# A change to a kernel

A Trainium2 kernel in Tile. Each change is traced through the code before it is run; then its result is given, and at the end why.

## The inputs

From the reference program:

~~~python
D_MODEL = 1024
BATCH = 1
SEQ = 1024
DEPTH = 2
N_MIXERS = 2
N_A_LAYERS = (DEPTH + 1) // 2
N_B_LAYERS = DEPTH // 2
HGRN_EXPAND = 128
HGRN_HEADS = D_MODEL // HGRN_EXPAND
HGRN_HEAD_K = HGRN_EXPAND
HGRN_HEAD_V = D_MODEL // HGRN_HEADS
HGRN_CHUNK = 32
CONV_WIDTH = 31
D_FF = 4 * D_MODEL
DEEPNORM_ALPHA = (2.0 * DEPTH) ** 0.25
DEEPNORM_BETA = (8.0 * DEPTH) ** -0.25
LN_EPS = 1e-5
RMS_EPS = 1e-6
GATE_EPS = 1e-6
kernel_name = "hgrn2_conformer_interleaved_deepnorm"
_drawn_inputs = setup_inputs
def setup_inputs(seed: int = 0) -> dict:
    key = jax.random.key(seed)
    ks = jax.random.split(key, 20)
    D, F, K = D_MODEL, D_FF, CONV_WIDTH
    beta = DEEPNORM_BETA
    def nrm(k, shape, scale):
        return jax.random.normal(k, shape, jnp.float32) * scale
    x = nrm(ks[0], (BATCH, SEQ, D), 1.0)
    ln_mix_g = 1.0 + nrm(ks[1], (DEPTH, D), 0.02)
    ln_mix_b = nrm(ks[2], (DEPTH, D), 0.02)
    ln_ffn_g = 1.0 + nrm(ks[3], (DEPTH, D), 0.02)
    ln_ffn_b = nrm(ks[4], (DEPTH, D), 0.02)
    ffn_w1 = nrm(ks[5], (DEPTH, D, F), D ** -0.5 * beta)
    ffn_w2 = nrm(ks[6], (DEPTH, F, D), F ** -0.5 * beta)
    col_scale = jnp.concatenate([jnp.ones((2 * D,), jnp.float32), jnp.full((D,), beta, jnp.float32),
                                 jnp.ones((D,), jnp.float32)])
    a_w_in = nrm(ks[7], (N_A_LAYERS, D, 4 * D), D ** -0.5) * col_scale
    a_lb_logits = nrm(ks[8], (N_A_LAYERS, D), 0.5)
    a_norm_g = 1.0 + nrm(ks[9], (N_A_LAYERS, D), 0.02)
    a_w_out = nrm(ks[10], (N_A_LAYERS, D, D), D ** -0.5 * beta)
    b_w_pw1 = nrm(ks[11], (N_B_LAYERS, D, 2 * D), D ** -0.5)
    b_b_pw1 = nrm(ks[12], (N_B_LAYERS, 2 * D), 0.02)
    b_w_dw = nrm(ks[13], (N_B_LAYERS, K, D), K ** -0.5)
    b_b_dw = nrm(ks[14], (N_B_LAYERS, D), 0.02)
    b_ln_g = 1.0 + nrm(ks[15], (N_B_LAYERS, D), 0.02)
    b_ln_b = nrm(ks[16], (N_B_LAYERS, D), 0.02)
    b_w_pw2 = nrm(ks[17], (N_B_LAYERS, D, D), D ** -0.5 * beta)
    b_b_pw2 = nrm(ks[18], (N_B_LAYERS, D), 0.02)
    return {"x": x, "ln_mix_g": ln_mix_g, "ln_mix_b": ln_mix_b, "ln_ffn_g": ln_ffn_g, "ln_ffn_b": ln_ffn_b,
            "ffn_w1": ffn_w1, "ffn_w2": ffn_w2,
            "a_w_in": a_w_in, "a_lb_logits": a_lb_logits, "a_norm_g": a_norm_g, "a_w_out": a_w_out,
            "b_w_pw1": b_w_pw1, "b_b_pw1": b_b_pw1, "b_w_dw": b_w_dw, "b_b_dw": b_b_dw,
            "b_ln_g": b_ln_g, "b_ln_b": b_ln_b, "b_w_pw2": b_w_pw2, "b_b_pw2": b_b_pw2}
def setup_inputs(seed=0):
    import zlib
    import numpy as np
    out = dict(_drawn_inputs(seed))
    spreads = {}
    factors = {'a_norm_g': 8.0,
     'b_b_pw1': 8.0,
     'b_b_dw': 7.133,
     'b_ln_g': 8.0,
     'b_ln_b': 8.0,
     'b_b_pw2': 4.16}
    for name, (base, spread) in spreads.items():
        noise = np.random.default_rng([zlib.crc32(name.encode()), seed]).standard_normal(out[name].shape)
        drawn = base * np.exp(spread * noise) if base else spread * noise
        out[name] = __import__('jax').numpy.asarray(drawn.astype(out[name].dtype))
    for name, factor in factors.items():
        out[name] = (out[name] * factor).astype(out[name].dtype)
    return out
~~~

## The kernel

This version passes the check below. Parts that the changes do not touch are left out, as marked.

~~~python
from contextlib import ExitStack
from math import prod
import concourse.bass as bass
import concourse.tile as tile
from concourse import mybir
from concourse.masks import make_identity
F32 = mybir.dt.float32
F32R = mybir.dt.float32r
I32 = mybir.dt.int32
AF = mybir.ActivationFunctionType
ALU = mybir.AluOpType
PSUM = bass.MemoryType.PSUM
# ... lines 13 to 15 left out
KB = D // P
H = 8
HT = 512
NTB = HT // P
# ... lines 20 to 22 left out
NEAR = 2
ALPHA = 4.0 ** 0.25
# ... lines 25 to 38 left out
        self.views, self.at = list(views), 0
# ... lines 40 to 42 left out
class Slots:
    def __init__(self, nc, vector, slots, raws=None, spare=None, rate=0, when=()):
        self.nc, self.vector, self.slots, self.raws = nc, vector, slots, raws
        self.queue, self.todo, self.behind = [], [], []
        self.spare, self.rate, self.when, self.made = spare, rate, when, 0
    def plan(self, aps):
        self.todo.extend(aps)
    def split(self, slot, raw, c=slice(None)):
        self.nc.scalar.copy(out=slot[:, 0, c], in_=raw[:, c])
        self.vector.tensor_tensor(out=slot[:, 1, c], in0=raw[:, c], in1=slot[:, 0, c].bitcast(F32), op=ALU.subtract)
    def load(self, pieces=1):
        src, slot = self.todo.pop(0), self.slots()
        self.queue.append(slot)
        if isinstance(src, tuple):
            for i in range(2):
                self.nc.sync.dma_start(out=slot[:, i].bitcast(F32), in_=src[i])
            yield
            return
        raw = self.raws() if self.raws else slot[:, 1].bitcast(F32)
        if self.behind:
            self.nc.gpsimd.tensor_copy(out=raw[:, :1], in_=self.behind.pop())
        step = 1024 // pieces
        for i in range(pieces):
            c = slice(i * step, (i + 1) * step)
            self.nc.sync.dma_start(out=raw[:, c], in_=src[:, c])
            self.split(slot, raw, c)
            yield
        self.count(slot)
    def count(self, slot):
        if self.spare:
            self.made += 1
            if self.made in self.when and self.made * self.rate // 8 > (self.made - 1) * self.rate // 8:
                self.spare(slot[:, 1, :1].bitcast(F32))
    def ahead(self, n):
        while self.todo and len(self.queue) < n:
            for _ in self.load():
                pass
    def take(self, n=1):
        self.ahead(n)
        got, self.queue = self.queue[:n], self.queue[n:]
        return got
class Forms(Slots):
    def __init__(self, nc, vector, slots, raws, sums, spare=None, rate=0, when=()):
        super().__init__(nc, vector, slots, raws, spare, rate, when)
        self.sums = sums
    def form(self, raw):
        slot = self.slots()
        self.split(slot, raw)
        self.queue.append(slot)
# ... lines 92 to 98 stand in the diff
        for ap in aps:
            a.append(self.raws())
            self.nc.sync.dma_start(out=a[-1], in_=ap)
        for x in a[skip:2]:
            self.form(x)
            yield
        s1 = self.add(a[2], a[3])
        s2 = self.add(s1, a[0])
        self.form(s2)
        yield
        self.form(s1)
        yield
        s2 = self.add(s2, a[1], s2)
        self.form(self.add(a[0], a[2], a[2]))
        yield
        self.form(s2)
        yield
        self.form(a[3])
        yield
    def ahead(self, n):
        while self.todo and len(self.queue) < n:
            units = self.todo[0]
            if isinstance(units[0], tuple):
                units = self.todo[0] = [self.unit(*u) for u in units]
            if all([next(u, units) is None for u in units]):
                continue
            self.todo.pop(0)
class LateForms(Forms):
    turned = True
    def unit(self, aps):
        a = []
        for ap in aps:
            a.append(self.raws())
            self.nc.sync.dma_start(out=a[-1], in_=ap)
        self.add(a[0], a[2], a[0])
        s = self.add(a[0], a[3])
        first, self.turned = self.turned, False
        if first:
            self.form(self.add(a[1], s, a[1]))
            yield
        self.form(s)
        yield
        self.form(self.add(a[2], a[3], a[2]))
        yield
        if not first:
            self.form(self.add(a[1], s, a[1]))
# ... lines 145 to 159 left out
class Background:
    def __init__(self):
        self.jobs, self.pooled, self.chores = [], [], []
# ... lines 163 to 176 left out
        at = next(jobs[0], jobs)
# ... lines 178 to 184 left out
    def chore(self):
        if self.chores:
            self.chores.pop(0)()
    def done(self):
        while self.chores:
# ... lines 190 to 198 left out
def body(ctx, tc, d, out):
# ... lines 200 to 203 left out
    space = ctx.enter_context(tc.tile_pool(name="space", bufs=1)).ring(KBYTES * 1024)
# ... lines 205 to 207 left out
        at, top = int(kb * 1024), KBYTES * 1024
# ... lines 209 to 216 left out
    def ring(kbs, shape, name, dt=F32):
        return Ring([view(kb, shape, dt, name) for kb in kbs])
    def run(kb, n, size):
        return [kb + i * size for i in range(n)]
    def slots(kbs, name):
        return ring(kbs, (2, 1024), name, F32R)
    def raws(kbs, name="raw"):
        return ring(kbs, (1024,), name)
# ... lines 225 to 239 left out
    bg = Background()
    vector = Clocked(nc.vector, bg.dve, vector_cost)
    tensor = Clocked(nc.tensor, bg.pe, tensor_cost)
    pool = Clocked(nc.gpsimd, bg.pool, pool_cost)
# ... lines 244 to 248 left out
    def product(ps, parts, start=True):
# ... lines 250 to 254 left out
        bg.chore()
        bg.pump()
# ... lines 257 to 278 left out
    x00, x10, x01, x11, t6 = [view(kb, (4, HT), F32, "xr") for kb in run(112, 5, 8)]
    a0, a1, a2, a3, s5 = [view(kb, (2, 1024), F32, "vr") for kb in run(152, 5, 8)]
    vd = [[dram.tile([P, NTB, HT], F32, name=f"vd{m}{n}") for n in range(2)] for m in range(2)]
    ticks, waiting = [0], []
    def later(n, job):
        if n:
            waiting.append((ticks[0] + n, job))
        else:
            job()
# ... lines 288 to 294 left out
    def block_sums(name, layer, c, after=None, gap=0, adds=None):
        t = sums[name, layer, c] = dram.tile([4, P, 1024], F32, name=f"sum_{name}{layer}{c}")
        v, w = t.rearrange("a p n -> p a n"), d[name][layer, c].rearrange("a p n -> p a n")
        queue = nc.sync if after is not None else nc.gpsimd
        if adds is not None:
            def copies(rows, after):
                nc.sync.dma_start(out=t[0:4:2, rows.start, 0:1], in_=after)
                queue.dma_start(out=v[rows, 0:2], in_=w[rows, 0:4:2])
                queue.dma_start(out=v[rows, 2:4], in_=w[rows, 0:2])
            copies(slice(16, P), after)
            adds.append(lambda after: copies(slice(0, 16), after))
            adds.append(lambda after: nc.gpsimd.dma_start(out=v[:, 0:2], in_=w[:, 2:4], accum_op=ALU.add))
            for i in (2, 3):
                adds.append(lambda after, i=i: nc.gpsimd.dma_start(out=v[:, i], in_=v[:, i - 1], accum_op=ALU.add, max_dma_last_dim=4096))
            return
        if after is not None:
            nc.sync.dma_start(out=t[0:4:2, 0, 0:1], in_=after)
        queue.dma_start(out=v[:, 0:2], in_=w[:, 0:4:2])
        later(gap // 2, lambda: queue.dma_start(out=v[:, 2:4], in_=w[:, 0:2]))
# ... lines 314 to 316 left out
        for i, part in enumerate(parts):
            later((i + 1) * gap, part)
    to_sum = [(*of, c) for of in (("w2", 0), ("w2", 1)) for c in range(NFC)]
    def sum_set(of):
        name, layer, c = of
        t = sums[of] = dram.tile([4, P, 1024], F32, name=f"sum_{name}{layer}{c}")
        v, w = t.rearrange("a p n -> p a n"), d[name][layer, c].rearrange("a p n -> p a n")
        def copy(k):
            return lambda: nc.gpsimd.dma_start(out=v[:, 2 * k : 2 * k + 2], in_=w[:, 0 : 4 - 2 * k : 2 - k])
        def chained(i):
            return lambda: nc.gpsimd.dma_start(out=v[:, i], in_=v[:, i - 1], accum_op=ALU.add, max_dma_last_dim=4096)
        return [copy(0), copy(1), lambda: nc.gpsimd.dma_start(out=v[:, 0:2], in_=w[:, 2:4], accum_op=ALU.add), chained(2), chained(3)]
# ... lines 329 to 338 left out
    def sum_pieces(name, layer, c):
        t = sums[name, layer, c] = dram.tile([4, P, 1024], F32, name=f"sum_{name}{layer}{c}")
        v, w = t.rearrange("a p n -> p a n"), d[name][layer, c].rearrange("a p n -> p a n")
        def copy(i, q):
            def go(after):
                nc.sync.dma_start(out=t[i : i + 1, 0, 0:1], in_=after)
                nc.sync.dma_start(out=v[:, i], in_=w[:, q])
            return go
        def add(out, x, **kw):
            return lambda after: nc.gpsimd.dma_start(out=out, in_=x, accum_op=ALU.add, **kw)
        def chained(i):
            return add(v[:, i], v[:, i - 1], max_dma_last_dim=4096)
        return [copy(0, 0), copy(1, 2), add(v[:, 0:2], w[:, 2:4]), copy(2, 0), chained(2), copy(3, 1), chained(3)]
# ... lines 352 to 354 left out
    def cut(hi, lo, raw):
        nc.scalar.copy(out=hi, in_=raw)
        vector.tensor_tensor(out=lo, in0=raw, in1=hi.bitcast(F32), op=ALU.subtract)
    def form_x(i):
        XF[i] = view({1: 0, 2: 16, 6: 32, 5: 48, 7: 64, 3: 80, 4: 96}[i], (2, 4, HT), F32R, f"xf{i}")
    def form_v(i):
        at = {1: (80, 88), 2: (96, 104), 5: (192, 200), 6: (208, 80), 7: (192, 200), 3: (208, 184), 4: (192, 200)}[i]
# ... lines 362 to 381 left out
    def v_out(i, t):
        ps = banks[:, 4 + t] if i in (2, 5, 3) else banks[:, t]
        o = VO[{1: 1, 2: 1, 6: 6, 3: 6, 5: 5, 7: 5, 4: 4}[i]][t]
        if i in (1, 6, 5):
            nc.scalar.copy(out=o, in_=ps)
# ... lines 387 to 389 left out
        elif i == 7:
            vector.scalar_tensor_tensor(out=o, in0=o, scalar=-1.0, in1=ps, op0=ALU.mult, op1=ALU.subtract)
# ... lines 392 to 430 left out
    def diff(out, x, y, ks):
        for k in ks:
            vector.tensor_tensor(out=out[:, k], in0=x[:, k], in1=y[:, k], op=ALU.subtract)
    def minus(out, x, y, ks):
        for k in ks:
            vector.scalar_tensor_tensor(out=out[:, k], in0=x[:, k], scalar=-1.0, in1=y[:, k], op0=ALU.mult, op1=ALU.subtract)
# ... lines 437 to 458 left out
    def bounds():
        vector.tensor_tensor(out=sm[:, 0], in0=lg, in1=lg, op=ALU.subtract)
# ... lines 461 to 463 left out
        vector.tensor_tensor(out=lb, in0=sm[:, 3], in1=sm[:, 3], op=ALU.subtract)
# ... lines 465 to 475 left out
    free = [view(kb, wide_t, F32, "pr") for kb in run(112, 5, 2)]
# ... lines 477 to 484 left out
    def make_form(wait=1):
# ... lines 486 to 495 left out
        def low():
            vector.tensor_tensor(out=lo, in0=raw, in1=hi.bitcast(F32), op=ALU.subtract)
# ... lines 498 to 506 left out
        def high():
            nc.scalar.copy(out=hi, in_=raw)
            later(wait, low)
# ... lines 510 to 515 left out
    def cutout(t, at, dims):
        return bass.AP(tensor=t.tensor, offset=t.offset + at, ap=[t.ap[0], *dims])
    def load_values(i, at=None):
        h, half = divmod(i, 2)
        vts[i] = vs() if at is None else at
        nc.sync.dma_start(out=vts[i], in_=vd[h // 4][half][:, :, h % 4 * P : (h % 4 + 1) * P])
    def recurrence(h):
        B = qk[h]
        Q, K = B[:, 0], B[:, 1]
        n2 = 2 * HT
        F, T = p1("f"), p1("T")
        fours = F.rearrange("p (b s) -> p b s", s=4)
        totals = {4: fours[:, :, 3]}
        at = 0
        for n in (8, 16, 32, 64, 128):
            totals[n] = T[:, at : at + n2 // n]
            at += n2 // n
        def total(n):
            t = totals[n].rearrange("p (b s) -> p s b", s=2)
            mul(totals[2 * n], t[:, 0], t[:, 1])
        def scale(n):
            nb = n2 // (2 * n)
            o, step = cutout(Q, n, [[n2 - n, 2], [2 * n, nb], [1, n]]), 4 if n == 4 else 1
            mul(o, o, cutout(totals[n], 0, [[step, 2], [2 * step, nb], [0, n]]))
        def levels(i, a, b):
            for s in range(0, n2, 32):
                c, r = divmod(s, P)
                tensor.matmul(level_ps[r : r + 32, c, 32 * i : 32 * i + 32], a[:, s : s + 32], b[:, s : s + 32], start=True, stop=True)
        def put(i):
            near = mask[:, i : i + 1, :].to_broadcast([P, 2 * NTB, 32]).bitcast(I32)
            vector.copy_predicated(blocks, near, level_ps[:, :, 32 * i : 32 * i + 32])
        def lay(r):
            nc.scalar.copy(out=A[r : r + 32, :, r : r + 32], in_=blocks[r : r + 32])
        def far(r):
            nc.scalar.copy(out=A[r : r + 32, :, r + 32 :], in_=level_ps[r : r + 32, :, r + 32 :])
        vector.tensor_scalar(out=F, in0=K, scalar1=GATE_EPS, scalar2=None, op0=ALU.max)
        later(1, lambda: nc.scalar.activation(K, K, AF.Identity, bias=qs, scale=-QSCALE))
        yield
        pairs, kpairs, kfours = F.rearrange("p (b s) -> p b s", s=2), K.rearrange("p (b s) -> p b s", s=2), K.rearrange("p (b s) -> p b s", s=4)
        mul(kpairs[:, :, 0], kpairs[:, :, 0], pairs[:, :, 1])
        mul(pairs[:, :, 1], pairs[:, :, 1], pairs[:, :, 0])
        yield
        mul(kfours[:, :, :2], kfours[:, :, :2], fours[:, :, 3:].to_broadcast([P, 2 * P, 2]))
        mul(fours[:, :, 2:], fours[:, :, 2:], fours[:, :, 1:2].to_broadcast([P, 2 * P, 2]))
        mul(Q, Q, F)
        yield
        rt, kd = p1("rt"), p1("kd")
        other, mine = [[n2 - 4, 2], [8, P], [1, 4]], [[n2 + 4, 2], [8, P], [1, 4]]
        vector.reciprocal(rt, totals[4])
        nc.scalar.copy(out=cutout(kd, 4, other), in_=cutout(B, 4, other))
        yield
        mul(cutout(kd, 0, mine), cutout(B, 0, mine), cutout(rt, 0, [[1, 2], [2, P], [0, 4]]))
        scale(4)
        yield
        total(4)
        total(8)
        yield
        levels(1, K, Q)
        levels(0, kd[:, 1], kd[:, 0])
        total(16)
        later(1, lambda: (scale(8), put(1)))
        yield
        total(32)
        later(1, lambda: put(0))
        yield
        if h == H - 1:
            load_values(2 * h, F[:, :HT].rearrange("p (a b) -> p a b", a=NTB))
        levels(2, K, Q)
        total(64)
        later(1, lambda: (scale(16), put(2)))
        yield
        for n in (32, 64):
            for s in range(0, n2, 2 * n):
                c, r = divmod(s, P)
                for q in range(0, n, 32):
                    tensor.matmul(level_ps[r + q : r + q + 32, c, r + n : r + 2 * n], K[:, s + q : s + q + 32], Q[:, s + n : s + 2 * n], start=True, stop=True)
            if n == 32:
                later(1, lambda: scale(32))
                later(2, lambda: [lay(r) for r in range(0, P, 32)])
                yield
        dec = p1("dec")
        later(1, lambda: (scale(64), vector.tensor_copy(out=dec, in_=totals[P])))
        later(2, lambda: [far(r) for r in range(0, P - 32, 32)])
        yield
        yield
        nk = 2 * NTB - 1
        for c in range(nk):
            tensor.transpose(out_ps[:, c, :], K[:, c * P : (c + 1) * P], ident)
        kt = p1("kt")
        later(1, lambda: [nc.scalar.copy(out=kt[:, c], in_=out_ps[:, c]) for c in (slice(NTB), slice(NTB, nk))])
        if h == H - 1:
            load_values(2 * h + 1, F[:, HT:].rearrange("p (a b) -> p a b", a=NTB))
        yield
        o, on = p1("o"), kt.rearrange("p a b -> p (a b)")
        ready, states = set(), [None]
        def settle(half):
            ss = stat.tile([P, 2, 4], F32, tag="ss", name="ss")
            cs = range(half * NTB, half * NTB + NTB)
            for c in cs:
# ... lines 615 to 617 left out
            def rest():
                for c in cs:
                    nc.scalar.activation(o[:, c], out_ps[:, c, :], AF.Copy, scale=ss[:, 0, c % NTB : c % NTB + 1])
                later(1, lambda: ready.add(half))
            later(4, rest)
        def give(half):
# ... lines 624 to 628 left out
            def end():
# ... lines 630 to 633 left out
                else:
                    later(2, store)
# ... lines 636 to 638 left out
            later(1, end)
# ... lines 640 to 658 left out
        later(1, lambda: chain(range(NTB)))
# ... lines 660 to 662 left out
        later(1, lambda: (chain(range(NTB, nk)), settle(0)))
        yield
        attend(range(NTB, 2 * NTB))
        later(1, lambda: (settle(1), sum_some(7)))
# ... lines 667 to 677 left out
        at = owners["at"] % 4
        owners["at"] += 1
        assert owners.get(at) not in gates, owners[at]
# ... lines 681 to 683 left out
    def silu(out, t, then):
        sg = p1("sq")
        nc.scalar.activation(sg, t, AF.Sigmoid)
        later(2, lambda: (mul(out, t, sg), then()))
    def evacuate(p, i, st, ps):
# ... lines 689 to 695 left out
        if i in (1, 6, 5):
            st[i] = take()
            nc.scalar.copy(out=st[i][0], in_=ps)
# ... lines 699 to 706 left out
        if i == 4:
# ... lines 708 to 713 left out
            later(2, lambda: (vector.scalar_tensor_tensor(out=t, in0=ps, scalar=-1.0, in1=sg, op0=ALU.mult, op1=ALU.mult), gate(t, at)()))
            return
        t, at = st[{2: 1, 7: 5, 3: 6}[i]]
        if i == 7:
            vector.scalar_tensor_tensor(out=t, in0=t, scalar=-1.0, in1=ps, op0=ALU.mult, op1=ALU.subtract)
        else:
            vector.tensor_tensor(out=t, in0=t, in1=ps, op=ALU.add)
        if kind == "g":
            later(2, lambda: silu(t, t, gate(t, at)))
        elif m == 0:
            later(2, lambda: silu(qk[j][:, 0, part], t, lambda: None))
        else:
            later(2, lambda: gated_key(t, 1.0))
    turn_of = {"z": 0, "a": 1, "b": 2}
    def pair_product(p, i, f, st):
        ps = banks[:, st["banks"]["a" if i == 2 else "b" if i in (5, 3) else "z"]]
        for k in range(4):
# ... lines 731 to 735 left out
            if k == 3:
                later(1 if p == len(PAIRS) - 1 and i in (3, 4) else 3, lambda: evacuate(p, i, st, ps))
            slot()
    def step():
# ... lines 740 to 747 left out
        for one in list(active):
# ... lines 749 to 752 left out
            later(1 if one is not active[0] and one[2] <= 6 else 0, go)
# ... lines 754 to 761 left out
    def gate_turn():
# ... lines 763 to 769 left out
        if loaded and loaded[0][0] in gates and loaded[0][2] <= now - 9 and not chain_due:
# ... lines 771 to 776 left out
            later(2, store)
    oT, ws = [None, None], [[None] * 4, [None] * 4]
    def part_in(hi, lo, src):
        nc.scalar.copy(out=hi, in_=src)
        later(2, lambda: vector.tensor_tensor(out=lo, in0=src, in1=hi.bitcast(F32), op=ALU.subtract))
# ... lines 782 to 803 left out
    def last_in(h, half, u):
        g = gates.pop((h, half))
        mul(u, u, g)
        later(1, lambda: part_in(oT[half][0][:, 0, h], oT[half][0][:, 1, h], u))
    def seam():
# ... lines 809 to 818 left out
        for n, job in plan:
            later(n, job)
# ... lines 821 to 826 left out
    p1 = Room(
        ((144, 152), (164, 172), (136, 144), (172, KBYTES)),
        {
            "qk": ((2, 2 * HT), 3), "kd": ((2, 2 * HT), 1), "at": (chunks, 1), "f": (two_t, 1), "o": (chunks, 1), "T": ((2 * P,), 1), "kt": (chunks, 1), "t": (wide_t, 4),
# ... lines 831 to 843 left out
    for p, (kind, j) in enumerate(PAIRS):
# ... lines 845 to 851 left out
        for i in ORDER:
# ... lines 853 to 857 left out
            later(2, make_form)
            if (p, ORDER.index(i)) in ((0, 1), (1, 0), (1, 6)):
                block_sums(*first.pop(0), gap=12)
        if kind == "q":
            later(4, lambda j=j: recs.append(j))
# ... lines 863 to 877 left out
    def split(hi, lo, ps, scale=None):
        if scale is None:
            nc.scalar.copy(out=hi, in_=ps)
            return vector.tensor_tensor(out=lo, in0=ps, in1=hi.bitcast(F32), op=ALU.subtract)
        else:
            nc.scalar.activation(hi, ps, AF.Copy, scale=scale)
            vector.scalar_tensor_tensor(out=lo, in0=ps, scalar=scale, in1=hi.bitcast(F32), op0=ALU.mult, op1=ALU.subtract)
# ... lines 885 to 904 left out
    def act_norm(yt, g, b, junk, behind=None):
        if behind is not None:
            nc.gpsimd.tensor_copy(out=junk[:, :1], in_=behind)
# ... lines 908 to 915 left out
    def norm(yt, g, b):
        mu, rs = moments(yt)
        vector.scalar_tensor_tensor(out=yt, in0=yt, scalar=mu, in1=g, op0=ALU.subtract, op1=ALU.mult)
        vector.scalar_tensor_tensor(out=yt, in0=yt, scalar=rs, in1=b, op0=ALU.mult, op1=ALU.add)
    def turn(yt, xt, t, k0, nk):
        for k in range(0, nk, 4):
            pt = aux()
            for j in range(4):
                tensor.transpose(pt[:, j, :], yt[:, (k0 + k + j) * P : (k0 + k + j + 1) * P], ident)
            split(xt[:, 0, k : k + 4, t * P : (t + 1) * P], xt[:, 1, k : k + 4, t * P : (t + 1) * P], pt)
    def keep(half, t, src):
        nc.sync.dma_start(out=kept[half][t], in_=src)
    bp2 = [None]
    kept = [dram.tile([NTB, P, D], F32, name=f"kept{h}") for h in range(2)]
    hf = [[{i: dram.tile([P, 1024], F32, name=f"hf{l}_{c}_{i}") for i in ORDER} for c in range(NFC)] for l in range(2)]
    ha = [dram.tile([P, 2048], F32, name=f"ha{c}") for c in range(NFC)]
    ready = {}
    ahead = [("wpw1", (j, i)) for j in range(KB) for i in (1, 0)] + [("wpw2", (n, k)) for n in range(2) for k in range(4)] + [("w1", (i,)) for i in range(4 * NEAR)] + [("w1q", (1, c, i)) for c in range(NEAR, NEAR + 3) for i in range(2)]
    def blocks(name, layer, c):
        return [d[name][layer, c, q] for q in range(4)]
    def forms_of(x, out, only=(5, 6, 7, 4)):
        t = {i: out(i) for i in only}
        if 5 in only:
            vector.tensor_tensor(out=t[5], in0=x[0][0], in1=x[0][1], op=ALU.subtract)
            vector.scalar_tensor_tensor(out=t[6], in0=t[5], scalar=-1.0, in1=x[1][1], op0=ALU.mult, op1=ALU.subtract)
        if 7 in only:
            vector.tensor_tensor(out=t[7], in0=x[1][1], in1=x[0][1], op=ALU.subtract)
        if 4 in only:
            vector.scalar_tensor_tensor(out=t[4], in0=t[6], scalar=-1.0, in1=x[1][0], op0=ALU.mult, op1=ALU.subtract)
        return t
    rings["mm"] = bank((0, 1, 2, 5, 6, 7))
    g, b = gain(192, "ln_mix", 0)
    y = [view(160 + 16 * h, (NTB, D), F32, "y") for h in range(2)][::-1]
    for half in range(2):
        for t in range(NTB):
            nc.sync.dma_start(out=y[half][:, t], in_=d["x"][half * HT + t * P : half * HT + (t + 1) * P])
    late_x = {4: view(212, (4, HT), F32, "x4")}
    early = [Slots(nc, vector, slots((204,), "fw"), raws((0,))), Slots(nc, vector, slots((112, 120), "fw"), raws((96, 100)))]
    early.append(Slots(nc, vector, slots((144,), "fw"), raws((152,))))
    xf = {i: view(kb, (2, 4, HT), F32R, f"x1f{i}") for i, kb in ((6, 0), (5, 16), (3, 32), (1, 64), (2, 80), (7, 96), (4, 128))}
    early[0].plan(blocks("w1q", 0, 0)[:1])
    early[1].plan([blocks("w1q", 0, 0)[1], blocks("w1q", 0, 1)[0]])
    early[2].plan(blocks("w1q", 0, 1)[1:2])
    temp, x01 = {}, {}
    def behind(late, early):
        tc.add_manual_dep(late.ins, early.ins.name, mybir.DependencyInfo(mybir.DependencyClass.NoSync, mybir.DependencyReason.DATA), reason="order")
    def of(x, t, i=slice(None)):
        return x[..., t * P : (t + 1) * P] if i == slice(None) else x[:, i, :, t * P : (t + 1) * P]
    def turned(yt, k0):
        pt = aux()
        for j in range(4):
# ... lines 967 to 973 stand in the diff
        if t < NTB - 1:
            return of(late_x[(7, 3)[k]], NTB - 1)
        return y[1][:, NTB - 2, k * HT : (k + 1) * HT].rearrange("p (a b) -> p a b", a=4)
    def x1_split(i, t, src):
# ... lines 978 to 984 stand in the diff
    def x1_second(t):
        s, pt = spot(t, 1), turned(y[1][:, t, :], 4)
        minus_both(s, temp[t], pt)
        nc.scalar.copy(out=of(late_x[3], t), in_=pt)
        less(of(late_x[7], t), of(late_x[3], t), x01[t])
        x1_split(6, t, s)
        x4 = of(late_x[4], t)
        minus_both(x4, s, of(xf[2], t, 0).bitcast(F32))
        less(x4, x4, of(xf[2], t, 1).bitcast(F32))
    def x1_late(i, k):
        nc.gpsimd.tensor_copy(out=xf[i][:, 0, k, :1], in_=fw.queue[0][:, 1, :1].bitcast(F32))
        split(xf[i][:, 0, k : k + 2], xf[i][:, 1, k : k + 2], late_x[i][:, k : k + 2])
    def x1_block(half, t):
        norm(y[half][:, t, :], g, b)
        keep(half, t, y[half][:, t, :])
        if half == 0:
            bg.chores += [lambda k=k: turn(y[0][:, t, :], xf[1 + k // 4], t, k, 4) for k in (0, 4)]
            return
        if t == 0:
            bg.done()
            late_x.update({i: view(kb, (4, HT), F32, "xl") for i, kb in ((7, 176), (3, 184))})
        if t < NTB - 1:
            bg.chores += [lambda: x1_first(t), lambda: x1_second(t)]
    for half in range(2):
        for t, n in early_out + ((0, 1), (1, 1), (3, 0), (2, 1), (3, 1)) if half == 0 else [(t, n) for t in range(NTB) for n in range(2)]:
            ps = acc()
            if half or (t, n) not in early_out:
                product(ps, wide(oT[half], t, ws[n]))
            yv = y[half][:, t, n * HT : (n + 1) * HT]
            vector.scalar_tensor_tensor(out=yv, in0=yv, scalar=ALPHA, in1=ps, op0=ALU.mult, op1=ALU.add)
            if n == 1:
                if half == 1 and t == 0:
                    early[0].ahead(1)
                x1_block(half, t)
                if half == 0 and t:
                    bg.chore()
    for e in early[1:]:
        e.ahead(2)
    def store(layer, c, i, q, src):
        dst = hf[layer][c][i].rearrange("p (q h n) -> p q h n", q=2, h=2)
        nc.sync.dma_start(out=dst if q is None else dst[:, q], in_=src)
    class Up:
        def __init__(self):
            self.layer, self.xf, self.turned = 0, xf, None
            self.zs, self.ws = bank((0, 1, 2, 5)), bank((6, 7))
            self.c = ring(run(56, 4, 2), wide_t, "c")
            self.hr = ring(run(168, 2, 8), (2, 2, HT), "hr")
            self.t = ring(run(184, 4, 2), (2, 256), "ht")
            self.of = {}
# ... lines 1034 to 1036 left out
        def settle(self, c):
            for q in range(2):
                self.first(self.of[c], q)
# ... lines 1040 to 1042 left out
        def form(self, c, i, f, copies=None, late=False):
            u = self.of.setdefault(c, {})
            opens, turned = (1, 2, 3 if c == self.turned else 5), c == self.turned
            for q in range(2):
                parts = [(two(f, slice((q * 4 + k) * P, (q * 4 + k + 1) * P)), two(self.xf[i], k)) for k in range(4)]
# ... lines 1048 to 1053 left out
                if i in (1, 6, opens[2]):
                    t = u[i, q] = (copies or self.c)()
                    nc.scalar.copy(out=t, in_=ps)
                elif i == 4:
                    self.put(u["h", q], 1, 0, self.c(), ps, -1.0)
                elif turned and i == 5:
# ... lines 1060 to 1063 left out
                    vector.tensor_tensor(out=u[5, q], in0=ps, in1=u[5, q], op=ALU.subtract)
# ... lines 1065 to 1073 left out
            if i == 4:
# ... lines 1075 to 1080 left out
                del self.of[c]
    class LateUp(Up):
        def __init__(self, xs):
            self.layer, self.xf, self.turned = 1, xs, NEAR
# ... lines 1085 to 1087 left out
            self.t = ring(run(112, 4, 2), (2, 256), "ht")
            self.p = ring((40,), (2, HT), "first")
            self.of = {}
        def bring(self, c):
            u = self.of[c] = {"p": self.p()}
# ... lines 1093 to 1097 left out
        def begin(self, c):
            u = self.of[c]
            for q in range(2):
                u["z", q] = self.zs()
                nc.scalar.copy(out=u["z", q], in_=u["p"][:, q])
    def soon(c, w, st, xs):
# ... lines 1104 to 1106 left out
        for i in (1, 2):
            (f,) = w.take(1)
            for q, ps in enumerate(pss):
                product(ps, [(two(f, slice((q * 4 + k) * P, (q * 4 + k + 1) * P)), two(xs[i], k)) for k in range(4)], i == 1)
                if i == 1:
                    nc.scalar.copy(out=v[:, q, 0], in_=ps)
# ... lines 1113 to 1116 left out
            w.ahead(3)
        nc.sync.dma_start(out=ha[c].rearrange("p (a n) -> p a n", n=256), in_=hr)
    def up_half(layer, c, half, w, st, xt, then=()):
# ... lines 1120 to 1123 left out
        for j in range(4):
# ... lines 1125 to 1127 left out
            w.ahead(3)
# ... lines 1129 to 1142 left out
    def plan_down(layer, fw, fh):
        fw.plan([form("w2", layer, c, i) for i in ORDER for c in range(NFC)])
        fh.plan([hf[layer][c][i] for i in ORDER for c in range(NFC)])
    def down_all(y, fw, fh, after, then, first):
        z, w = [banks[:, gi] for gi in range(4)], [banks[:, 4 + gi] for gi in range(4)]
        place = {1: (0, 0, ALU.add), 2: (0, 0, ALU.add), 6: (0, 1, ALU.add), 5: (1, 1, ALU.subtract), 7: (1, 1, ALU.subtract)}
        place.update({3: (0, 1, ALU.add), 4: (1, 0, ALU.subtract)})
        def one(gi, i, f, h, start=False):
# ... lines 1151 to 1163 left out
        for i in ORDER:
            for c in range(NFC if i != 4 else 2):
                f, h = fw.take(), fh.take()
                if (i, c) in first:
                    first[i, c](f[0][:, 1, :1].bitcast(F32))
                fw.ahead(4)
                fh.ahead(4)
                for gi in range(4):
                    one(gi, i, f, h, c == 0 and i in (1, 2, 5))
                    if c == NFC - 1:
                        into(gi, i)
            if i == 3:
                if then:
                    bp2[0] = vec(216, "b_pw2", 0)
                rings["aux"] = bank((4, 5))
                rows = [lambda gi=gi: after(gi // 2, 2 + gi % 2) for gi in range(4)]
                for _ in range(2 if then else 4):
                    rows.pop(0)()
        f, h = fw.take(NFC - 2), fh.take(NFC - 2)
        for gi in range(4):
            for c in range(0, NFC - 2, 2):
                one(gi, 4, f[c : c + 2], h[c : c + 2])
            into(gi, 4)
            if gi == 0:
                rings["aux"] = bank((0, 4))
            if gi == 1 and then:
                then()
            end = after(gi // 2, gi % 2)
            if gi == 1:
                while rows:
                    rows.pop(0)()
            if end:
                end()
    hold, staged = [], []
    def spare(after, late_cast=False):
        if not hold:
            return
        slot, raw = hold
        now = stat.tile([P, 2, 4], F32, tag="ss", name="ss")[:, 0, :1]
        nc.vector.tensor_copy(out=now, in_=after)
        if staged:
            key = staged.pop()
            if late_cast:
                nc.gpsimd.tensor_copy(out=slot[:, 0, :1], in_=now)
            nc.scalar.copy(out=slot[:, 0].bitcast(F32R), in_=raw)
            vector.tensor_tensor(out=slot[:, 1].bitcast(F32R), in0=raw, in1=slot[:, 0], op=ALU.subtract)
            ready[key] = tuple(dram.tile([P, 1024], F32, name=f"ready{len(ready)}_{i}") for i in range(2))
            for i in range(2):
                nc.sync.dma_start(out=ready[key][i], in_=slot[:, i])
        if ahead:
            name, at = ahead.pop(0)
            nc.gpsimd.tensor_copy(out=raw[:, :1], in_=now)
            nc.sync.dma_start(out=raw, in_=d[name][at])
            staged.append((name, at))
# ... lines 1218 to 1229 stand in the diff
    up.ws = bank((6, 7, 3, 4))
    summing = []
    for c in range(NFC):
        for i in ORDER[2 if c < 2 else 0 :]:
            (f,) = fw.take(1)
            fw.ahead(3)
            if (c, i) == (0, 7):
                bg.done()
            up.form(c, i, f)
            if summing:
                summing.pop(0)(f[:1, 1, :1].bitcast(F32))
        if c in (0, 2):
            summing += sum_pieces(*to_sum.pop(0))
        if c == 0:
            up.settle(1)
            hold += [view(208, (2, 1024), F32, "spare"), view(216, (1024,), F32, "next")]
    y = [view(32 + 16 * h, (NTB, D), F32, "y") for h in range(2)]
    fw = Slots(nc, vector, slots([112, 120, 144, 152, 128, 136, 168], "dw"), raws([192, 196, 200, 204, 160, 164], "dr"), spare, 6, range(10, 50))
    fh = Slots(nc, vector, slots([0, 8, 16, 24, 96, 104, 176], "dh"))
    g, b = gain(184, "ln_ffn", 0)
    def residual(after, which):
        for half, t in which:
            nc.gpsimd.tensor_copy(out=y[half][:, t, :1], in_=after)
            nc.sync.dma_start(out=y[half][:, t, :], in_=kept[half][t])
    every = [(half, t) for half in range(2) for t in range(NTB)]
    xa, xb = half_x(64, "xa"), half_x(112, "xb")
    x2T, sT, x3T = [xa, xb], [xa, xb], [xa, None]
    def to_conv(half, t):
        def normed():
            if half == 0 and t % 2:
                norm(y[half][:, t, :], g, b)
            else:
                act_norm(y[half][:, t, :], g, b, (wa if half else fw).raws(), x2T[0][:, 1, KB - 1, 2 * P - 1 : 2 * P].bitcast(F32) if half else None)
            if half == 1 or t < 2:
                keep(half, t, y[half][:, t, :])
        def turned():
            turn(y[half][:, t, :], x2T[half], t, 0, KB)
            if half == 0 and t > 1:
                yt = y[half][:, t, :]
                vector.scalar_tensor_tensor(out=yt, in0=yt, scalar=ALPHA, in1=bp2[0], op0=ALU.mult, op1=ALU.add)
                keep(half, t, yt)
        if half == 0:
            normed()
        else:
            bg.chores.append(normed)
        bg.chores.append(turned)
    wa = Slots(nc, vector, slots([192, 200, 208, 96, 104, 176], "wa"), raws(run(20, 3, 4)))
    steps = [(w[:-1], int(w[-1])) for w in SEQ.split()]
    def plan_conv():
# ... lines 1279 to 1287 left out
        wa.ahead(2)
    plan_down(0, fw, fh)
    down_all(y, fw, fh, to_conv, plan_conv, {(1, 2): lambda after: residual(after, every)})
    assert not ahead and not staged
    nc.sync.dma_start(out=sm[:, :2], in_=d["lmix"])
    rings["mm"] = bank((1, 5, 2, 6))
    stA = {"hr": ring(run(0, 2, 8), (8, 256), "ha"), "r": ring(run(16, 2, 2), wide_t, "r")}
# ... lines 1295 to 1300 left out
    def pointwise(half, j):
# ... lines 1302 to 1305 left out
        wa.ahead(3)
        if len(conv) >= 6:
            bg.flush(conv[-6])
# ... lines 1309 to 1313 left out
        else:
            nc.scalar.copy(out=u[:, :PAD], in_=halo[:, j, :])
        vector.scalar_tensor_tensor(out=u[:, PAD:], in0=pa, scalar=par[:, BPW1 + j : BPW1 + j + 1], in1=sg, op0=ALU.add, op1=ALU.mult)
        if half == 0:
            nc.scalar.copy(out=halo[:, j, :], in_=u[:, HT:])
# ... lines 1319 to 1321 left out
        bg.pooled.append(pooled[-1])
        bg.jobs.append(conv[-1])
# ... lines 1324 to 1340 left out
    def convolve(half, j, u, sums, other):
# ... lines 1342 to 1353 left out
        bg.flush(other)
# ... lines 1355 to 1357 left out
        def back():
            pt = aux()
            for t in range(NTB):
                tensor.transpose(pt[:, t, :], cb[:, t * P : (t + 1) * P], ident)
            nc.scalar.copy(out=ct[half][:, :, j * P : (j + 1) * P], in_=pt)
# ... lines 1363 to 1369 left out
    def normalise(half):
        for job in conv[KB * half : KB * half + KB]:
            bg.flush(job)
# ... lines 1373 to 1396 left out
    def finish(half):
        st = sT[half]
        def one(j):
            pt = rings["aux"]()
            for t in range(NTB):
                tensor.transpose(pt[:, t * P : (t + 1) * P], ct[half][:, t, j * P : (j + 1) * P], ident)
# ... lines 1403 to 1405 left out
            nc.scalar.activation(sg, pt, AF.Sigmoid, bias=bj, scale=gj)
            nc.scalar.activation(z, pt, AF.Identity, bias=bj, scale=gj)
# ... lines 1408 to 1411 left out
        bg.chores += [lambda j=j: (one(j), one(j + 1)) for j in range(0, KB, 2)]
    def second(half):
# ... lines 1414 to 1425 left out
        def back(t):
# ... lines 1427 to 1429 left out
            for k in range(0, KB, 4):
                pt = aux()
                for j in range(4):
                    tensor.transpose(pt[:, j, :], y[:, t, (k + j) * P : (k + j + 1) * P], ident)
                o = raw().rearrange("p (a b) -> p a b", a=4)
                for j in range(4):
                    nc.scalar.activation(o[:, j], pt[:, j], AF.Identity, bias=sm[:, 1, k + j : k + j + 1], scale=sm[:, 0, k + j : k + j + 1])
                cut(xt[:, 0, k : k + 4, t * P : (t + 1) * P], xt[:, 1, k : k + 4, t * P : (t + 1) * P], o)
        for n, t in ((n, t) for n in range(2) for t in range(NTB)):
            if t == 0:
                w = wa.take(4)
                wa.ahead(2)
# ... lines 1442 to 1444 left out
            if n == 0 and (half == 1 or t < 2):
# ... lines 1446 to 1448 left out
                ahead = vector.scalar_tensor_tensor(out=yv, in0=yv, scalar=ALPHA, in1=bp[:, HT:], op0=ALU.mult, op1=ALU.add)
                if half == 1:
                    behind(ahead, gated[half])
            else:
                vector.tensor_tensor(out=yv, in0=yv, in1=ps, op=ALU.add)
            if n == 1:
                if half == 1:
                    norm(y[:, t, :], g, b)
                    keep(half, t, y[:, t, :])
                    bg.chores.append(lambda t=t: back(t))
# ... lines 1459 to 1464 left out
                bg.chores.append(lambda t=t: back(t))
    def late_forms():
# ... lines 1467 to 1472 left out
        def less(o, p, q):
            vector.tensor_tensor(out=o, in0=p, in1=q, op=ALU.subtract)
        def minus_both(o, p, t, k):
            vector.scalar_tensor_tensor(out=o, in0=p, scalar=-1.0, in1=part(t, 0, k), op0=ALU.mult, op1=ALU.subtract)
            less(o, o, part(t, 1, k))
        def cut_form(i, k, s):
            cut(xs[i][:, 0, k : k + 2], xs[i][:, 1, k : k + 2], s)
        def both(o, t, k1, u, k2):
            less(o, part(t, 0, k1), part(u, 0, k2))
            vector.tensor_tensor(out=o, in0=o, in1=part(t, 1, k1), op=ALU.add)
            less(o, o, part(u, 1, k2))
# ... lines 1484 to 1503 left out
        bg.chores.extend(jobs)
        return xs, last, end
    for op, i in steps:
        if op + str(i) in ("P10", "S0", "S1", "UA0", "UB0"):
            bg.done()
        bg.hold = op in ("N", "F", "S") or bg.hold and op == "P1"
        if op == "S":
            gate[:2] = sT[i][:, 1, KB - 1, :1].bitcast(F32), [ct[i][:, NTB - 1, :1]] * 2
            wa.behind = [gate[0]] * (3 if i == 0 else 0)
        bg.margin = 12.0 if op == "S" else 5.0 if op in ("N", "F") else 0.0 if op != "P1" else bg.margin
# ... lines 1514 to 1521 left out
        elif op == "UA":
            if i == 0:
                residual_of(1, view(32, (NTB, D), F32, "y"))
                for of in to_sum:
                    block_sums(*of, x3T[0][:2, 1, KB - 1, HT - 1 :].bitcast(F32), adds=adds)
# ... lines 1527 to 1529 left out
        elif op == "UB":
            if i == 0:
                wa.raws = None
                wa.slots = slots((192, 200, 208, 96), "wa")
                stB = {"hr": ring(run(0, 2, 16), (8, 2, 256), "hb"), "r": ring(run(128, 2, 2), wide_t, "r"), "t": ring(run(112, 4, 4), (2, 2, 256), "ht")}
                xs, sevenths, last_form = late_forms()
            if i == NEAR - 1:
                bg.done()
                lf = LateForms(nc, vector, slots((104, 200, 208, 96, 192), "fw"), raws((176, 180, 184, 188)), raws((44,), "sum"))
                lf.todo = [[(blocks("w1q", 1, c),)] for c in range(NEAR, NFC)]
                lf.ahead(1)
# ... lines 1541 to 1547 left out
                up_half(1, i, 1, wa, stB, x3T[1], (lambda: None, lambda: lf.ahead(2), lambda: lf.ahead(3), begin))
            else:
                up_half(1, i, 1, wa, stB, x3T[1])
        else:
# ... lines 1552 to 1555 left out
            for k in LATER if i > NEAR else (3, 6, 5, 7, 4):
                (f,) = lf.take(1)
                lf.ahead(3)
                up.form(i, k, f)
                if i == NFC - 1 and k == 6:
                    fw = Slots(nc, vector, slots([48, 104, 200, 208, 144, 152, 160], "dw"), raws([40, 176, 180, 44, 140, 136], "dr"))
                    fh = Slots(nc, vector, slots([56, 32, 0, 8, 64, 72, 80], "dh"))
                    plan_down(1, fw, fh)
                if i == NFC - 1 and k in (6, 5):
                    fw.ahead(1 if k == 6 else 2)
                    fh.ahead(1 if k == 6 else 2)
# ... lines 1567 to 1569 left out
    def last_norm(half, t):
# ... lines 1571 to 1576 left out
        def end():
            for n in range(2):
                c = slice(n * HT, (n + 1) * HT)
                vector.scalar_tensor_tensor(out=yt[:, c], in0=yt[:, c], scalar=mu, in1=g[:, c], op0=ALU.subtract, op1=ALU.mult)
# ... lines 1581 to 1584 left out
    def back(after, n):
        residual(after, every[2 * n : 2 * n + 2])
# ... lines 1587 to 1591 left out
    hooks = {(1, 1 + n): lambda after, n=n: back(after, n) for n in range(NTB)}
    hooks.update({(1, c): lambda after, ts=ts: [scaled(t) for t in ts] for c, ts in ((5, (0,)), (6, (1, 2)), (7, (3,)))})
    hooks[2, 1] = lambda after: [add(after[:2]) for add in adds]
    down_all(y, fw, fh, last_norm, None, hooks)
# ... lines 1596 to 1651 left out
~~~

## The check

Each version is built for the chip and then run in the instruction-level simulator with its race detector on. The run must end, and the outputs must be finite and agree with the reference within bounds. A version can fail by a data race, a semaphore race, a deadlock, NaN or inf, wrong values, a read of memory that it has not written, or a refusal by the build. The simulator fills memory that was never written with NaN and refuses most reads of bytes that still belong to an earlier tile. Tile gives a tile its slot at its first write; tiles of one tag take their slots in the order in which the code first writes them, while other ready work may be reordered; a deadlock over slots is found when the kernel is built. The race detector takes semaphore waits and drains, with what follows from them, as order. Queue order serves between TensorE's matmuls and transposes, except in the row-tile case below; on another engine it does not order a compute instruction's write after an earlier compute instruction's read, whatever the distance. It also counts as data races, when nothing orders them, two engines on one PSUM bank and 32-partition quadrant, reads included; two matmuls from different row tiles of one tiling mode into one bank and quadrant; and two Pool instructions in which different Q7 cores both read or both write the same 16 partitions, the cores being counted from each operand's start partition. A wait on an engine's compute instruction covers its earlier compute instructions. Most reads of SBUF or PSUM bytes last written under another tensor's name are refused, padding included.

## Change 1, to the kernel above

~~~diff
--- before.py
+++ after.py
@@ -92,7 +92,7 @@
         self.count(slot)
     def add(self, x, y, out=None):
         out = self.sums() if out is None else out
-        self.vector.tensor_tensor(out=out, in0=x, in1=y, op=ALU.add)
+        self.added = self.vector.tensor_tensor(out=out, in0=x, in1=y, op=ALU.add)
         return out
     def unit(self, aps, skip=0):
         a = []
@@ -967,7 +967,7 @@
             tensor.transpose(pt[:, j, :], yt[:, (k0 + j) * P : (k0 + j + 1) * P], ident)
         return pt
     def less(out, x, y):
-        vector.tensor_tensor(out=out, in0=x, in1=y, op=ALU.subtract)
+        return vector.tensor_tensor(out=out, in0=x, in1=y, op=ALU.subtract)
     def minus_both(out, x, y):
         vector.scalar_tensor_tensor(out=out, in0=x, scalar=-1.0, in1=y, op0=ALU.mult, op1=ALU.subtract)
     def spot(t, k):
@@ -978,7 +978,9 @@
         split(of(xf[i], t, 0), of(xf[i], t, 1), src)
     def x1_first(t):
         s, pt = spot(t, 0), turned(y[1][:, t, :], 0)
-        less(s, of(xf[1], t, 0).bitcast(F32), pt)
+        turned_less = less(s, of(xf[1], t, 0).bitcast(F32), pt)
+        if t == NTB - 1:
+            behind(turned_less, fw.added)
         vector.tensor_tensor(out=s, in0=s, in1=of(xf[1], t, 1).bitcast(F32), op=ALU.add)
         x1_split(5, t, s)
         temp[t], x01[t] = s, pt
@@ -1218,12 +1220,12 @@
     fw = Forms(nc, vector, slots((112, 120, 48, 144, 152), "fw"), raws(run(192, 4, 4)), raws(run(160, 2, 4), "sum"), lambda after: spare(after, True), 3, range(44))
     fw.todo = [[(blocks("w1q", 0, c), 2 if c < 2 else 0)] for c in range(NFC)]
     up = Up()
-    bg.chores += [lambda: None, lambda: x1_first(NTB - 1), lambda: x1_second(NTB - 1)] + [lambda: None] * 3
+    bg.chores += [lambda: None] * 2 + [lambda: x1_first(NTB - 1), lambda: x1_second(NTB - 1)] + [lambda: None] * 2
     bg.chores += [lambda i=i, k=k: x1_late(i, k) for i in (7, 3, 4) for k in (0, 2)]
     up.form(0, 1, early[0].take(1)[0])
+    fw.ahead(1)
     up.form(0, 2, early[1].take(1)[0], late=True)
     up.form(1, 1, early[1].take(1)[0], ring((208, 210), wide_t, "c1"))
-    fw.ahead(1)
     up.form(1, 2, early[2].take(1)[0], late=True)
     up.settle(0)
     fw.ahead(3)
~~~

### Trace

1. The diff by hunk.
 - `Forms.add` keeps its returned instruction in `self.added`.
 - `less` returns its instruction.
 - `x1_first` adds, for `t == NTB - 1` (3), a NoSync edge that puts its first `less` after `fw.added`.
 - The chore list changes from one blank, first, second, three blanks to two blanks, first, second, two blanks.
 - `fw.ahead(1)` moves from after `up.form(1, 1, ...)` to before `up.form(0, 2, ...)`. It touches the fw raws at 192 KiB and up, the sums at 160 and 164, and slot 112.

2. Is `fw.added` set when the chore reads it? `product` calls `bg.chore()`, and `up.form` has a loop of two over `q`. The body is partly left out; one product per `q` is taken. Form (0,1) pops the two blanks. Then `fw.ahead(1)` runs, and form (0,2) pops `x1_first(3)` and `x1_second(3)`. Chunk 0 has `skip` 2, so `a[2:2]` is empty and the first `next` traces `s1 = add(a[2], a[3])`, `s2 = add(s1, a[0])` and `form(s2)`. `added` therefore names the `s2` add. The name exists, and both instructions are VectorE's.

3. Do the other chores keep their place? Both lists hold six entries before `x1_late`. Forms (0,1), (0,2) and (1,1) pop six, so `x1_late(7, 0)` first runs in form (1,2), as before. `fw.queue[0]` exists by then. This point closes.

4. Where do the fw raws land? Four raws lie at 192, 196, 200 and 204. The gains `g, b` at 192 were last used by `norm` in `x1_block`, earlier in the code. Early slot 204 (204 to 212) is read by form (0,1), which is also earlier. Nothing printed after the moved call reads either.

5. Where does slot 112 stand? `early[1]` has slots (112, 120) and two loads, taken by forms (0,2) and (1,1). Whichever load sits at 112, its matmuls now follow, in the code, the `form(s2)` that writes fw's first slot at 112. Under slot allocation the new tile's first write waits for the old tile's release, hence for those matmuls. They need only the early weights and `xf`, so other ready work can go first. Alone this need not be a cycle. It does show that the moved call now asks for space with readers still to come.

6. Where do the sums stand? `raws(run(160, 2, 4), "sum")` gives tiles at 160 to 164 and 164 to 168. In `y = [view(160 + 16 * h, ...)][::-1]` a view of (4, 1024) fp32 is 16 KiB. The reversed list makes `y[1]` the view at 160 to 176. Blocks 0 and 1 of `y[1]` lie exactly under the two sums.

7. Who still uses `y[1]` after the moved call? `x1_first(3)` transposes from `y[1][:, 3]`, and its `spot(3, 0)` is `y[1][:, NTB - 2, 0:512]`, which `less` writes. `x1_second(3)` writes and reads the other half of block 2. Before the change both chores were popped by forms (0,1) and (0,2), ahead of `fw.ahead(1)`, so every accessor of `y[1]` preceded the sums in the code. Now they follow. Their bytes, 168 to 176, do not meet the sums', but they belong to the same tile as 160 to 168.

8. Can reordering save this as in step 5? The add of `s1` is the first write of the sum at 160, so it needs `y[1]` released. The release depends on all accessors of `y[1]`, `turned_less` among them. The new edge holds `turned_less` behind `fw.added`, the `s2` add. `s2` reads `s1`, and also first writes the sum at 164, under the same `y[1]`. The chain is: `s1` add waits for the `y[1]` release, the release waits for `turned_less`, `turned_less` waits for the `s2` add, and the `s2` add waits for the `s1` add. The ring closes on every schedule. A NoSync edge is no semaphore wait, but it still binds the scheduler's order.

9. The body of `view` is left out. If space were handed over by bytes rather than by whole tile, the sums would be clear of blocks 2 and 3, and the overwrite at 112 from step 5 would remain. The tiles come from `tile_pool(...).ring(...)`, which points to release per tile.

10. Weighing: the cycle between the `y[1]` release and the new ordering edge needs no particular timing, and the scheduler would meet it while building. A refused read of slot 112 ranks second, and only if allocation does not wait for later readers. The forecast is a deadlock found at build.

Verdict before the run: it deadlocks (chance of passing: 8 in 100).

### Result

The version deadlocked.

~~~text
DeadlockException: Deadlock detected!
Tile dr_7201 (needed by I-7250, InstDMACopy from kernel.py::67) is waiting for a slot of tag 'ring_66_270' of pool 'space' (bufs=1); live tiles on the bytes of that tag's free slots: raw_5048.
Tile dr_7202 (needed by I-7253, InstDMACopy from kernel.py::67) is waiting for a slot of tag 'ring_66_271' of pool 'space' (bufs=1); live tiles on the bytes of that tag's free slots: raw_5049.
Tile dr_7199 (needed by I-7241, InstDMACopy from kernel.py::67) is waiting for a slot of tag 'ring_66_268' of pool 'space' (bufs=1); live tiles on the bytes of that tag's free slots: raw_5046.
Tile sum_5052 (needed by I-5097, InstTensorTensor from kernel.py::157) is waiting for a slot of tag 'ring_66_230' of pool 'space' (bufs=1); live tiles on the bytes of that tag's free slots: y_4471.
Tile dr_7200 (needed by I-7247, InstDMACopy from kernel.py::67) is waiting for a slot of tag 'ring_66_269' of pool 'space' (bufs=1); live tiles on the bytes of that tag's free slots: raw_5047.
Tile hr_5061 (needed by I-5208, InstActivation from kernel.py::1038) is waiting for a slot of tag 'ring_66_239' of pool 'space' (bufs=1); live tiles on the bytes of that tag's free slots: y_4471.
Tile hr_5062 (needed by I-5210, InstActivation from kernel.py::1038) is waiting for a slot of tag 'ring_66_240' of pool 'space' (bufs=1); live tiles on the bytes of that tag's free slots: xl_4787.
If tiles on the same bytes must be live at the same time, give one of them other bytes, for example with offset= or a larger ring window.
  line 1650, in kernel: with tile.TileContext(nc, schedule_with_timeline_sim=True) as tc, ExitStack() as ctx:
~~~

## Trying a fix

Step 8 found the fault. In the message, `sum_5052`, needed by I-5097 from line 157, is step 8's first sum, and `y_4471` is its unreleased `y[1]`. The `dr` and `hr` tiles wait downstream or on the same tile. The repair must drop the edge that closes the ring.

~~~diff
--- before.py
+++ after.py
@@ -979,7 +979,5 @@
     def x1_first(t):
         s, pt = spot(t, 0), turned(y[1][:, t, :], 0)
-        turned_less = less(s, of(xf[1], t, 0).bitcast(F32), pt)
-        if t == NTB - 1:
-            behind(turned_less, fw.added)
+        less(s, of(xf[1], t, 0).bitcast(F32), pt)
         vector.tensor_tensor(out=s, in0=s, in1=of(xf[1], t, 1).bitcast(F32), op=ALU.add)
         x1_split(5, t, s)
~~~

Without the edge, the two chores can finish with `y[1]` while the sums wait, and the adds then follow its release. The earlier `fw.ahead(1)` and the shifted chores stay. Slot 112 waits for matmuls traced later, but those need nothing that `fw` forms. The remaining risk is that view placement treats those later readers differently, or that a cycle in the left-out parts was hidden. Passing is likely. Chance of passing: 80 in 100.

The patched version passed the check.

The run confirms that dropping the edge is enough in the simulator; the patched version was not run on a chip. The patch cures the fault for the check. It keeps the earlier `fw.ahead(1)` and the shifted chores, and gives up the requested order of `less` after `fw.added`. "The repair must drop the edge" is too strong: sums on bytes clear of `y[1]` would also open the ring, untested. The message prints the wait of `hr_5061` on `y_4471`; that the `dr` tiles and `hr_5062` wait downstream is likely, not printed.

## Why change 1 failed

The deciding rule is that a first write on occupied bytes waits for the old tile's release, and the release depends on all accessors of that tile, those traced later included. It comes from Tile's release rule and agrees with the message. Before the change no edge held an accessor of `y[1]` behind an add that needed its release, and both x1 chores stood before `fw.ahead(1)`.

On a chip. The build stops while the instructions are being ordered, so no program exists and nothing reaches a chip.

The trace in hindsight. The forecast was right. Step 8 decided it, resting on steps 2, 6 and 7. Steps 2, 3 and 7 take one product per `q`, and that call is left out. Step 9 doubted whether release goes by whole tile: the message holds the sum back for `y[1]`, though the late x1 accesses touch only 168 to 176.

Step 10's second candidate, a refused read of slot 112, did not appear. The patched version still traces `fw.ahead(1)` before forms (0, 2) and (1, 1), which take the early weights at 112 and 120, and it passed. Allocation therefore waited for the later readers of 112, as step 5 expected. The same holds for `y[1]`: the x1 chores are still traced after the sums' first writes, so that order alone was harmless.

To carry over. When a manual ordering edge is added together with a moved call that first writes new tiles, check whether the instruction held back, or one that waits for it, touches the old tile on those bytes. If the edge puts it behind an instruction that needs that tile's release, the build deadlocks.
